# A change to a kernel

A Trainium2 kernel in raw Bass. Each change is traced through the code before it is run; then its result is given, and at the end why.

## The inputs

From the reference program:

~~~python
D_MODEL = 1024
BATCH = 1
SEQ = 512
DEPTH = 1
HEAD_DIM = 64
NA_HEADS = 8
NA_WIDTH = NA_HEADS * HEAD_DIM
NA_ROWS = 8
NA_COLS = 16
GRID_W = 64
DIL_PAIRS = ((128, 1), (512, 4), (2048, 16))
NB_GROUPS = len(DIL_PAIRS)
NB_HEADS_PER_GROUP = 4
NB_HEADS = NB_GROUPS * NB_HEADS_PER_GROUP
NB_WIDTH = NB_HEADS * HEAD_DIM
ALIBI_MAX_EXP = 8.0
LOCAL_QBLOCK = 64
D_FF = 2816
N_IN = 3 * NA_WIDTH + 3 * NB_WIDTH + 2 * D_MODEL
NORM_EPS = 1e-6
ATTN_SCALE = HEAD_DIM ** -0.5
DEPTH_2 = 2
PLE_DIM = 256
ROPE_THETA = 10000.0
EPS = 1e-6
NEG_INF = -1e30
A_HEADS = 8
A_KV_GROUPS = 2
A_CMP_LEN = 32
A_CMP_STRIDE = 16
A_CMP_HIDDEN = 256
A_SEL_LEN = 64
A_TOPK = 16
A_WINDOW = 512
A_Q_CHUNK = 128
A_FORCE_BONUS = 1e4
B_HEADS = 8
B_KV_HEADS = 2
B_WINDOW = 128
B_BLOCK = 128
C_HEADS = 8
C_Q_RANK = 256
C_KV_RANK = 256
C_NOPE = 64
C_ROPE = 32
C_V = 64
C_Q_BLOCK = 128
D_FF_2 = int(math.ceil(8 * D_MODEL / 3 / 256)) * 256
A_Q = A_HEADS * HEAD_DIM
A_KV = A_KV_GROUPS * HEAD_DIM
def setup_inputs(seed=0):
    out = dict(first_inputs(seed))
    for name, value in second_inputs(seed + 1).items():
        if name != "x":
            out[name + "_2"] = value
    return out
def setup_inputs(seed=0):
    import zlib
    import numpy as np
    out = dict(_drawn_inputs(seed))
    spreads = {}
    factors = {'ffn2_post_g': 3.46,
     'mix_norm_2': 4.234,
     'a_cmp_pos_k_2': 8.0,
     'b_sinks_2': 8.0,
     'c_q_norm_2': 8.0,
     'c_kv_norm_2': 8.0,
     'ple_norm_2': 7.033}
    for name, (base, spread) in spreads.items():
        noise = np.random.default_rng([zlib.crc32(name.encode()), seed]).standard_normal(out[name].shape)
        drawn = base * np.exp(spread * noise) if base else spread * noise
        out[name] = jnp.asarray(drawn.astype(out[name].dtype))
    for name, factor in factors.items():
        out[name] = (out[name] * factor).astype(out[name].dtype)
    return out
~~~

## The kernel

This version passes the check below. Parts that the changes do not touch are left out, as marked.

~~~python
from contextlib import ExitStack
import numpy as np
import concourse.bass as bass
from concourse import mybir
F32 = mybir.dt.float32
F32R = mybir.dt.float32r
I32 = mybir.dt.int32
ALU = mybir.AluOpType
ACT = mybir.ActivationFunctionType
AX = mybir.AxisListType.X
T = 512
DM = 1024
KC = 8
# ... lines 14 to 36 left out
LANDINGS = ([f"w{i}" for i in range(NRAW)] + [f"x{i}" for i in range(KC)] + ["g", "c"]
            + [f"m{i}" for i in range(NMISC)] + [f"h{i}" for i in range(NSWAP)] + [f"o{i}" for i in range(KC)])
# ... lines 39 to 69 left out
class Lane:
# ... lines 71 to 76 left out
    def wait_ge(self, *events):
        for ev in events:
            if ev is None or (self.dry and not isinstance(ev, list)):
                continue
            if isinstance(ev, list):
# ... lines 82 to 94 left out
class Ring:
# ... lines 96 to 108 left out
    def give(self, i, *events):
        self.free[i] = list(events)
        self.out.remove(i)
class Plan:
# ... lines 113 to 149 left out
        before = ("land", sem, self.landed[sem]) if sem in self.landed else None
# ... lines 151 to 159 left out
    def lay(self):
# ... lines 161 to 165 left out
        self.xT = t([128, KC, T], 0)
        self.hT = t([128, 2, KC, T], 16 * K, F32R)
        self.fT = t([128, KC, T], 16 * K)
# ... lines 169 to 172 left out
        self.gn = t([128, len(GAINS), KC], o)
        self.gcn = t([128, 8], o + 416)
        self.gh = t([128, 2, KC], o + 448)
# ... lines 176 to 190 left out
        self.acc_tok = None
# ... lines 192 to 201 left out
    def stream(self, ahead, on=("act", "dve")):
        u = len(self.units) - 1
        self.step("stream", load_to=u + ahead + 2, split_to=u + ahead, on=on)
# ... lines 205 to 213 left out
    def dense4(self, names, xs):
        got = [self.OB.take() for _ in names]
        us = [self.unit(name, m, 0, K, ahead=3 - k) for k, (name, m) in enumerate(names)]
        order = [(c, k) for c in range(KC - 2) for k in range(4)] + [(c, k) for k in range(4) for c in (KC - 2, KC - 1)]
        n = self.step("dense4", banks=[g[1] for g in got], bts=[g[2] for g in got], us=us, order=order,
                      xs=[xs(c) for c in range(KC)], load_to=us[3][0] + 4, split_to=us[3][0] + 2)
        self.stage()
        return [(g[0], g[1], (n, "pe", k)) for k, g in enumerate(got)]
    def turned(self):
        fs = list(self.turns)
        self.turns.clear()
        for fn in fs:
            fn()
    def stage(self):
        if self.queue:
            self.queue.pop(0)()
            if not self.factor_due:
                for fn in reversed(self.late):
                    fn()
                self.late.clear()
        self.turned()
    def split(self, hi, lo, src, *t):
        n = self.step("split", hi=hi, lo=lo, src=src, t=list(t))
        return [(n, "a"), (n, "d")]
    def square_in(self, src, first, *t, on="pool"):
        if first:
            n = self.step("square", src=src, q=None, f=self.acc_free, t=list(t))
            return (n, "a"), (n, "a")
        i, q, f = self.tmp.take()
        n = self.step("square", src=src, q=q, f=f, t=list(t), acc_t=self.acc_tok, on=on)
        self.tmp.give(i, (n, "p"))
        return (n, "p"), (n, "a")
    def rms(self, width, tok, dst, free, n=4, squares=(), summed=None):
        got, held = [], []
        summed = [] if summed is None else summed
        def first():
            b, bank, bt = self.PB.take()
            s = self.step("var", bank=bank, bt=bt, tok=tok, cols=n, width=width, v_free=self.v_free,
                          accs=squares or [[self.acc]])
            summed.append((s, "pe"))
            if not squares:
# ... lines 255 to 269 left out
    def gained(self, gi, c, *t):
        n = self.step("gain", gi=gi, c=c, t=list(t))
        return [(n, "a"), (n, "d")]
    def factor(self, n=4, behind=0):
        first, second, got = self.rms(DM, self.acc_tok, self.rstd[:], self.vec_now(), n=n)
# ... lines 275 to 284 left out
    def down(self, name, nk, xs, post, early=False, at=()):
        for m in range(KC):
# ... lines 287 to 289 left out
            parts = [(name, m, c0 * 128, list(range(c0, min(c0 + 8, nk)))) for c0 in range(0, nk, 8)]
            b, bank, tok = self.dense(parts, xs)
            if m == KC - 1 and early:
                self.stream(3)
            self.PB.give(b, *post(m, bank, tok))
    def add_post(self, free):
        ft = []
        def post(m, bank, tok):
            self.acc_tok, r = self.square_in(bank[:], m == 0, tok, on="dve" if m == KC - 1 else "pool")
# ... lines 299 to 340 left out
    def postnorm(self, gain, ft, xt, gi, product, store, n=4):
        first, second, got = self.rms(DM, self.acc_tok, self.rstd[:], self.vec_now())
        self.stream(4, on=("act",))
# ... lines 344 to 350 left out
        self.stream(4, on=("dve",))
        pt = product(3)
        store(3)
        new, ht = [], []
# ... lines 355 to 358 left out
        for c in range(KC):
            i, h, s = nxt
            b = (self.step("added", c=c, h=h, t=[(s, "h"), xt[c]]), "d")
            self.tmp.give(i, b)
            if c < KC - 1:
                nxt = normed(c + 1)
            ht.append(self.gained(gi, c, b, pt))
            new.append(b)
        for c in range(KC):
            self.acc_tok, r = self.square_in(self.xT[:, c, :], c == 0, new[c], on="dve")
            new[c] = [new[c], r]
        self.factor(n, behind=1)
        return new, ht
    def ffn(self, name, ht, hook=None, wide=False):
# ... lines 373 to 375 left out
        def gate_up(works, free):
            ws = []
            for j, ring, bg, g, tg, bu, u_, tu in works:
                i, s, f = self.tmp.take()
                ie, e1, fe = self.tmp.take()
                ws.append(dict(j=j, g=g, tg=tg, u=u_, tu=tu, s=s, f=f, e=e1, fe=fe, hi=hid[:, 0, j, :], lo=hid[:, 1, j, :],
                               slots=(i, ie)))
            n = self.step("swiglu", ws=ws, r=self.rf_tok, free=free)
            for W, (j, ring, bg, g, tg, bu, u_, tu) in zip(ws, works):
# ... lines 385 to 390 left out
        if wide:
            r = self.dense4([(name + "_g", 0), (name + "_u", 0), (name + "_g", 1), (name + "_u", 1)], self.hs(ht))
            j0 = 2
        for j in range(j0, FC):
            two = self.dense([(name + "_g", j, 0, list(range(8)))], self.hs(ht)) + self.dense(
                [(name + "_u", j, 0, list(range(8)))], self.hs(ht))
# ... lines 397 to 403 left out
    def attend(self, slots, fill=()):
# ... lines 405 to 408 left out
        for s in range(n + 2):
# ... lines 410 to 458 left out
            back, self.behind = self.behind, []
            for f in back:
# ... lines 461 to 483 left out
    def gates(self, name, ms, H):
        def one(m):
            ring = self.OB if self.inside and len(self.OB.out) + self.unopened < 3 else self.PB
            b, bank, tok = self.dense([(name, m, 0, list(range(8)))], H, ring=ring)
            def tangent():
                i, s, f = self.tmp.take()
                n = self.step("sigmoid", g=bank, tg=tok, s=s, f=f, r=self.rf_tok)
# ... lines 491 to 498 left out
    def batches(self, us):
# ... lines 500 to 511 left out
        return [list(two) for two in zip(*halves)]
# ... lines 513 to 522 left out
    def project(self, name, m, xs, dst, free, view=lambda a: a, M=128):
        return self.evacuate(self.PB, *self.dense([(name, m, 0, list(range(8)))], xs, M), dst, free, view=view, M=M)
# ... lines 525 to 535 left out
    def tokens_first(self, name, ncol, per, xs, dst, free, toks_of=None, nk=8, by=None):
# ... lines 537 to 539 left out
        for k0 in range(0, nk, per):
            u, wh, wl = self.unit(name, 0, k0 * ncol, per * ncol)
            ws = []
            for j in range(per):
                xh, xl, xt = xs(k0 + j)
                ws.append(dict(k=k0 + j, wh=wh[:, j * ncol:(j + 1) * ncol], wl=wl[:, j * ncol:(j + 1) * ncol], xt=xt,
# ... lines 546 to 553 left out
    def go(self):
# ... lines 555 to 560 left out
        xt = [self.landing(f"x{c}") for c in range(KC)]
# ... lines 562 to 565 left out
        ht = []
        for c in range(KC):
            ht.append(self.gained(0, c, xt[c]))
            if c == 0:
                self.step("stream", load_to=-1, split_to=0, on=("act", "dve"))
            self.acc_tok, r = self.square_in(self.xT[:, c, :], c == 0, xt[c])
        self.factor()
        xs = self.ffn("f1", ht, hook=self.rope_tables())
# ... lines 574 to 577 left out
        xt, ht = self.postnorm(lambda c: self.gh[:, 0, c:c + 1], ft, xt, 2, product, store)
        H = self.hs(ht)
# ... lines 580 to 726 left out
        mg = tile([128, 2, KC, T], RA + 40 * K, F32R)
        xs = self.merge(mg, fr, [
            ("ga", 0, [("bra", 0, list(range(4)))], lambda c: (oa[:, 0, c, :], oa[:, 1, c, :], oa_t)),
            ("gb", 0, [("brb", 0, list(range(6)))], lambda c: (ob[:, 0, c, :], ob[:, 1, c, :], ob_t[c]))], 4,
# ... lines 731 to 735 left out
        self.down("wo", KC, xs, post, early=True, at=((1, fetch), (4, halves)))
        xt, ht = self.postnorm(lambda c: self.gn[:, 3, c:c + 1], ft, xt, 4, product, store)
        xs = self.ffn("f2", ht, wide=True)
# ... lines 739 to 742 left out
        xt, ht = self.postnorm(lambda c: self.gh[:, 1, c:c + 1], ft, xt, 6, product, store)
        for L in range(2):
            xt, ht = self.layer(L, xt, ht)
        first, second, got = self.rms(DM, self.acc_tok, self.rstd[:], self.vec_now())
        first()
        second()
        for c in range(KC):
            i, h, f = tmp.take()
            n = self.step("final", c=c, h=h, f=f, r=got[0], t=xt[c])
# ... lines 752 to 788 left out
    def merge(self, mg, fr, branches, group, hooks=None, view=None):
        toks = [None] * KC
        back = Ring([self.tile([128, T], self.RA + (80 + 2 * i) * K) for i in range(4)])
        back.free = [[fr] for _ in range(4)]
        order = [(m0, n, m) for m0 in range(0, KC, group) for n in range(len(branches)) for m in range(m0, m0 + group)]
        got = []
        def fetch(j):
            if j < len(order):
                _, n, m = order[j]
                at, stored = self.gate_at[branches[n][0], branches[n][1] + m]
                i, g, f = back.take()
# ... lines 800 to 803 left out
        for j, (m0, n, m) in enumerate(order):
# ... lines 805 to 822 left out
            back.give(i, d)
# ... lines 824 to 839 left out
        before = ("land", sem, self.landed[sem]) if sem in self.landed else None
# ... lines 841 to 858 left out
    def layer(self, L, xt, ht):
# ... lines 860 to 862 left out
        H = self.hs(ht)
        fr = self.now()
        s_ = str(L)
# ... lines 866 to 882 left out
        def latents():
            summed = []
            low = tile([128, 4, T], RA + 24 * K)
            squares = [low[:, m, :] for m in range(4)]
            toks = [(self.step("copied", dst=squares[m], src=cf[:, m, :], t=[ct[m], fr], square=True), "a") for m in range(4)]
            first, second, got = self.rms(256, toks, rs2[:, 0, :], fr, squares=[squares[0:2], squares[2:4]], summed=summed)
            def last():
# ... lines 890 to 893 left out
                for m in range(4):
                    i, h, f = tmp.take()
                    k = self.step("scaled", h=h, src=cf[:, m, :], g=self.gcn[:, 4 * L + m:4 * L + m + 1], factor=rs2[:, m // 2, :],
# ... lines 897 to 905 left out
        def roped(name, m, dst, fr=fr, then=None):
            b, bank, tok = self.dense([(name, m, 0, list(range(8)))], H)
# ... lines 908 to 918 left out
        if L == 0:
# ... lines 920 to 927 left out
        def kpe():
            b, bank, tok = self.dense([("kpe" + s_, 0, 0, list(range(8)))], H)
# ... lines 930 to 1018 left out
        s_t = self.load(snk, D["sinks"][L], fr)
# ... lines 1020 to 1063 left out
        w2_t = self.load(w2[:], D["w2"][L], fr)
        p_t = self.load(pos[:], D["cpos"][L], fr)
# ... lines 1066 to 1068 left out
        def keys(kv):
# ... lines 1070 to 1080 left out
            else:
                b, bank, tok = self.dense([("kc" + s_, 1, 0, list(range(8)))], H)
# ... lines 1083 to 1162 left out
                    def cmp_scores(qt=qt):
                        b, bank, bt = OB.take()
                        i, S, f = tmp.take()
                        n = self.step("cmp_score", qt=qt, bank=bank, bt=bt, qq=qq, qt_=qt_, kcm=kcm, kc_t=kc_t, S=S, f=f,
                                      sgs=sgs, sgt=sgt)
                        OB.give(b, (n, "b"))
                        cmp_[qt] = (i, S, (n, "d"))
                    def cmp_turn(qt=qt):
                        i, S, d = cmp_[qt]
                        b, bank2, bt = PB.take()
                        ip, PT, f = tmp.take()
                        n = self.step("cmp_turn", S=S, t=d, bank=bank2, bt=bt, PT=PT, f=f)
                        tmp.give(i, (n, "pe"))
                        PB.give(b, (n, "d"))
                        cmp_[qt] = (ip, PT, (n, "d"))
                    def cmp_values(qt=qt):
                        ip, PT, d = cmp_[qt]
                        ob_ = OB.take()
                        n = self.step("cmp_value", PT=PT, t=d, bank=ob_[1], bt=ob_[2], bd=bd, vc_t=vc_t)
                        tmp.give(ip, (n, "pe"))
                        obk[qt] = ob_
                    def opn(kind=kind, h=h, f_=cmp_values):
                        if h == 0 and kind == 0:
                            f_()
                    def post(qt=qt, kind=kind, h=h, f_=cmp_scores, g_=cmp_turn):
                        if h == 0 and kind == 0:
                            g_(qt)
                        if h == 0 and kind == 1 and qt < 3:
                            f_(qt + 1)
                    if qt == 0 and kind == 0 and h == 0:
                        first_scores = cmp_scores
                    def done(tok, es, qt=qt, kind=kind, h=h):
                        if h != 7 or kind == 0:
                            return
                        w_ = self.split_out(oa, obk[qt][1], qt, tok)
                        OB.give(obk[qt][0], *w_)
                        oa_t.extend(w_)
                    def gate(n, qt=qt, kind=kind, h=h):
                        c = 3 * h + kind + 1
                        return sgs[:, qt, c:c + 3 * (n - 1) + 1:3], sgt
                    us.append(causal_units(
                        lambda h=h, qt=qt, p0=p0: qq[p0:p0 + 64, h % 4, qt * 128:(qt + 1) * 128],
                        lambda qt=qt, p0=p0, kk=kk: kk[p0:p0 + 64, 0:(qt + 1) * 128],
                        lambda h=h, kkt=kkt: [qt_[h % 4], kkt],
                        lambda h=h, qt=qt, kind=kind: [va[:, j, kind * 128 + (h // 4) * 64:kind * 128 + (h // 4) * 64 + 64]
                                                       for j in range(qt + 1)],
                        lambda: v_t, h, qt, 0.125, col, open=opn, post=post, done=done, most=4, add=True, gate=gate,
                        sms=columns(S_SM, col, 1), rss=columns(S_RS, col, 1),
                        o=lambda qt=qt, h=h: half_out(obk[qt][1], h), ot=lambda qt=qt: obk[qt][2]))
        opened[13]()
        first_scores()
        opened[14]()
        at = {1: 15, 4: 16, 7: 17, 10: 18, 13: 19, 16: 20, 19: 21, 22: 22, 23: 23}
        self.attend(self.batches(us), [[opened[at[i]]] if i in at else None for i in range(24)])
        fr = self.now()
        mg = tile([128, 2, KC, T], RA + 48 * K, F32R)
        r4 = list(range(4))
        xs = self.merge(mg, fr, [
            ("gate" + s_, 16, [("br2c" + s_, 0, r4)], lambda c: (oc[:, 0, c, :], oc[:, 1, c, :], oc_t)),
            ("gate" + s_, 8, [("br2b" + s_, 0, r4)], lambda c: (ob[:, 0, c, :], ob[:, 1, c, :], ob_t)),
            ("gate" + s_, 0, [("br2a" + s_, 0, r4)], lambda c: (oa[:, 0, c, :], oa[:, 1, c, :], oa_t))], 2)
        def residual(gi, xt):
            new, ht = [], []
            def post(m, bank, tok):
                n = self.step("plus", m=m, bank=bank, t=[tok, xt[m]])
                d = (n, "d")
                w_ = self.gained(gi, m, d)
                self.acc_tok, r = self.square_in(self.xT[:, m, :], m == 0, d)
                ht.append(w_)
                new.append([d, r, w_])
                return [d]
            return post, new, ht
        post, xt, ht = residual(7 + 3 * L, xt)
        self.down("wo2" + s_, KC, xs, post)
        self.factor()
        xs = self.ffn("f3" + s_, ht)
        post, xt, ht = residual(8 + 3 * L, xt)
        self.down("f3" + s_ + "_d", FC, xs, post)
        self.factor()
        H = self.hs(ht)
# ... lines 1243 to 1249 stand in the diff
                back[m] = (i, o, self.load(o[:], D["embeds"][8 * L + m], f, self.embedded[L, m]))
        def gate(m, bg, gb, tg):
            i, s, f = tmp.take()
            io, o, to = back[m]
            k = self.step("gated", g=gb, tg=tg, o=o, to=to, s=s, f=f, r=self.rf_tok, sum=None)
            PB.give(bg, (k, "g"))
# ... lines 1256 to 1263 stand in the diff
            bring(m + 2)
            bg, gb, tg = self.dense([("plg" + s_, m, 0, list(range(8)))], H)
            if L == 0 and m == 3:
# ... lines 1267 to 1283 stand in the diff
            self.factor()
        return xt, ht
S_NM, S_SM, S_RS = 0, 32, 64
WINDOWS = (0, 8, 24, 32)
def head_out(bank, h):
    return bank[64 * (h % 2):64 * (h % 2) + 64, (h // 2) * 128:(h // 2) * 128 + 128]
def half_out(bank, h):
    return bank[64 * (h // 4):64 * (h // 4) + 64, (h % 4) * 128:(h % 4) * 128 + 128]
def perm_tile(a, g, t):
    if g == 0:
        return a[:, t * 128:(t + 1) * 128]
    return a.rearrange("p (l r) -> p r l", r=4)[:, t, :]
def by_residue(a, g, t):
    if g > 0:
        return a[:, t * 128:(t + 1) * 128]
    return a.rearrange("p (r l) -> p l r", r=4)[:, 32 * t:32 * t + 32, :]
def perm_all(a, g):
    return a if g == 0 else a.rearrange("p (l r) -> p r l", r=4)
def residues(stm, bank, g, t):
    src = bank[0:4, 0:256].rearrange("p (k c) -> p k c", k=2)
    if g > 0:
        return [(stm[32 * t:32 * t + 4, 2 * g:2 * g + 2, :], src)]
    return [(stm[32 * r:32 * r + 4, 0:2, 32 * t:32 * t + 32], src[:, :, r:r + 125:4]) for r in range(4)]
def tensor(e, P):
    pe = e.eng
    def three(o, wh, wl, xh, xl, start, stop):
        pe.matmul(o, wh, xh, start=start, stop=False)
        pe.matmul(o, wh, xl, start=False, stop=False)
        return pe.matmul(o, wl, xh, start=False, stop=stop)
    for s in P.steps:
        kind, n = s["kind"], s["n"]
        if kind == "here":
            e.here((n, "pe"))
        elif kind == "dense":
            e.wait_ge(s["bt"])
            for i, (u, tiles) in enumerate(s["parts"]):
                if u is not None:
                    e.wait_ge(("hi", u), ("lo", u))
                for j, (wh, wl, xh, xl, xt) in enumerate(tiles):
                    e.wait_ge(xt)
                    end = j == len(tiles) - 1
                    ins = three(s["bank"], wh, wl, xh, xl, i == 0 and j == 0, end and i == len(s["parts"]) - 1)
                    if end:
                        e.then_inc(ins, "sums", ("used", u), (n, "pe"))
        elif kind == "dense4":
            for c, k in s["order"]:
                u = s["us"][k][0]
                xh, xl, xt = s["xs"][c]
                e.wait_ge(("hi", u), ("lo", u), xt, s["bts"][k])
                wh, wl = (w[:, c * 128:(c + 1) * 128] for w in s["us"][k][1:])
                ins = three(s["banks"][k][:], wh, wl, xh, xl, c == 0, c == KC - 1)
                if c == KC - 1:
                    e.then_inc(ins, "sums", ("used", u), (n, "pe", k))
        elif kind == "tokens":
            u = s["u"]
            e.wait_ge(("hi", u), ("lo", u))
            for i, w in enumerate(s["ws"]):
                e.wait_ge(w["xt"])
                first, last = w["k"] == 0, w["k"] == s["nk"] - 1
                for t in range(4):
                    e.wait_ge(s["bts"][t])
                    o = s["outs"][t]
                    pe.matmul(o, w["hh"][t], w["wh"], start=first, stop=False)
                    pe.matmul(o, w["hh"][t], w["wl"], start=False, stop=False)
                    ins = pe.matmul(o, w["hl"][t], w["wh"], start=False, stop=last)
                    if t == 3 and i == len(s["ws"]) - 1:
                        e.then_inc(ins, "sums", ("used", u), (n, "pe", t))
                    elif last:
                        e.then_inc(ins, "sums", (n, "pe", t))
        elif kind == "var":
            e.wait_ge(s["bt"], s["tok"], P.one_tok)
            for k, accs in enumerate(s["accs"]):
                for c in range(s["cols"]):
                    for i, acc in enumerate(accs):
                        a = acc[:, c * 128:(c + 1) * 128] if c < 4 else acc[:, c - 4:c - 4 + 509:4]
                        ins = pe.matmul(s["bank"][:, 4 * k + c:4 * k + c + 1], a, P.ones[:, 0:1], start=i == 0,
                                        stop=i == len(accs) - 1)
            e.then_inc(ins, "stats", (n, "pe"))
        elif kind == "rstd":
            e.wait_ge(s["bt"], (n, "d"), P.one_tok)
# ... lines 1364 to 1463 left out
def scalar(e, P):
# ... lines 1465 to 1474 left out
    for s in P.steps:
# ... lines 1476 to 1480 left out
        elif kind == "stream":
            if "act" in s["on"]:
# ... lines 1483 to 1494 left out
        elif kind == "gain":
            e.wait_ge(s["t"], P.g_tok)
            gi, c = s["gi"], s["c"]
            e.then_inc(act.activation(P.hT[:, 0, c, :], P.xT[:, c, :], ACT.Copy, scale=P.gn[:, gi, c:c + 1]), "acts", (n, "a"))
        elif kind == "square":
# ... lines 1500 to 1561 left out
        elif kind == "copied":
            e.wait_ge(s["t"])
            e.then_inc(act.activation(s["dst"], s["src"], ACT.Square if s.get("square") else ACT.Copy), "acts", (n, "a"))
# ... lines 1565 to 1585 left out
def vector(e, P):
# ... lines 1587 to 1597 left out
    for s in P.steps:
# ... lines 1599 to 1609 left out
        elif kind == "stream":
            if "dve" in s["on"]:
                rests(s)
        elif kind == "square":
            if s["q"] is not None and s["on"] == "dve":
                e.wait_ge((n, "a"), s["acc_t"])
                vec(dve.tensor_tensor(P.acc[:], P.acc[:], s["q"][:], ALU.add), (n, "p"))
        elif kind == "gain":
            gi, c = s["gi"], s["c"]
            e.wait_ge((n, "a"), s["t"], P.g_tok)
            vec(dve.scalar_tensor_tensor(P.hT[:, 1, c, :], P.xT[:, c, :], P.gn[:, gi, c:c + 1], P.hT[:, 0, c, :].bitcast(F32),
# ... lines 1621 to 1639 left out
        elif kind == "added":
            x = P.xT[:, s["c"], :]
            e.wait_ge(s["t"])
            vec(dve.tensor_tensor(x, x, s["h"][:], ALU.add), (n, "d"))
        elif kind == "swiglu":
            for w in s["ws"]:
                e.wait_ge(w["tg"], w["f"], s["r"])
# ... lines 1647 to 1737 left out
        elif kind == "gated":
            x = s["s"]
            e.wait_ge(s["tg"], s["r"], s["f"])
# ... lines 1741 to 1743 left out
        elif kind == "sigmoid":
            e.wait_ge(s["tg"], s["r"], s["f"])
# ... lines 1746 to 1871 left out
        elif kind == "plus":
            x = P.xT[:, s["m"], :]
            e.wait_ge(s["t"])
            vec(dve.tensor_tensor(x, x, s["bank"][:], ALU.add), (n, "d"))
        elif kind == "ple":
            x = P.xT[:, s["m"], :]
            e.wait_ge(s["t"])
            vec(dve.scalar_tensor_tensor(x, s["s"][:], 0.5, x, ALU.mult, ALU.add), (n, "d"))
        elif kind == "final":
            c = s["c"]
            e.wait_ge(s["f"], s["r"], s["t"])
            vec(dve.scalar_tensor_tensor(s["h"][:], P.xT[:, c, :], P.gn[:, 12, c:c + 1], P.rstd[:], ALU.mult, ALU.mult), (n, "d"))
def gpsimd(e, P):
    pool = e.eng
    for s in P.steps:
# ... lines 1887 to 1892 left out
        elif kind == "square":
            if s["q"] is not None and s["on"] == "pool":
# ... lines 1895 to 1906 left out
def sync(e, P):
# ... lines 1908 to 1916 left out
    for s in P.steps:
        kind, n = s["kind"], s["n"]
        if kind == "begin":
            sp.dma_start(P.gn[:], P.D["gains"]).then_inc(e.sems["g"], 16)
            for c in range(KC):
                sp.dma_start(P.xT[:, c, :], P.D["xT"][:, c, :]).then_inc(e.sems[f"x{c}"], 16)
# ... lines 1923 to 2028 left out
def kernel(**inputs):
# ... lines 2030 to 2033 left out
    A["xT"] = _rows(I["x"][0])
# ... lines 2035 to 2040 left out
    A["gains"] = np.ascontiguousarray(np.stack(gains).reshape(len(GAINS), KC, 128).transpose(2, 0, 1))
# ... lines 2042 to 2099 left out
    out = nc.dram_tensor("out_0", (KC, 128, T), F32, kind="ExternalOutput").ap()
# ... lines 2101 to 2104 left out
~~~

## The check

Each version is built for the chip and then run in the instruction-level simulator with its race detector on. The run must end, and the outputs must be finite and agree with the reference within bounds. A version can fail by a data race, a semaphore race, a deadlock, NaN or inf, wrong values, a read of memory that it has not written, or a refusal by the build. The simulator fills memory that was never written with NaN and refuses most reads of bytes that still belong to an earlier tile.

## Change 1, to the kernel above

~~~diff
--- before.py
+++ after.py
@@ -1243,7 +1243,11 @@
         fr = self.now()
         if L == 0:
             fetch, halves, product, store = self.embed(1, 4, RA, RA + 8 * K, fr, raw_at=RA + 16 * K)
-        new, back = [], {}
+        new, back, due, ht = [], {}, [], []
+        def squares():
+            for f in due:
+                f()
+            due.clear()
         def bring(m):
             if m < KC:
                 i, o, f = tmp.take()
@@ -1256,8 +1260,11 @@
             tmp.give(io, (k, "o"))
             n = self.step("ple", m=m, s=s, t=[(k, "o"), xt[m]])
             tmp.give(i, (n, "d"))
-            self.acc_tok, r = self.square_in(self.xT[:, m, :], m == 0, (n, "d"), on="dve" if m == KC - 1 else "pool")
-            new.append([(n, "d"), r])
+            new.append([(n, "d")])
+            def square():
+                self.acc_tok, r = self.square_in(self.xT[:, m, :], m == 0, (n, "d"), on="dve" if m == KC - 1 else "pool")
+                new[m].append(r)
+            due.append(square)
         bring(0)
         bring(1)
         for m in range(KC):
@@ -1267,17 +1274,21 @@
                 fetch()
             if L == 0 and m == 5:
                 halves()
+            squares()
             if L == 0 and m == KC - 1:
                 for j in range(4):
                     product(j)
+                ht = [self.gained(9, c, new[c], tg) for c in range(3)]
             if self.factor_due:
                 self.late.append(lambda a=(m, bg, gb, tg): gate(*a))
             else:
                 gate(m, bg, gb, tg)
         xt = new
-        ht = []
+        if L == 1:
+            squares()
         if L == 0:
-            ht = [self.gained(9, c, xt[c], tg) for c in range(KC)]
+            ht += [self.gained(9, c, xt[c], tg) for c in range(3, KC)]
+            squares()
             xt = [[a, b] for a, b in zip(xt, ht)]
             for j in range(4):
                 store(j)
~~~

### Trace

1. The diff, hunk by hunk.
- Hunk 1: `new, back = [], {}` becomes `new, back, due, ht = [], {}, [], []`. `squares()` runs and then clears the closures in `due`.
- Hunk 2: in `gate`, `new.append([(n, "d"), r])` becomes `new.append([(n, "d")])`. The `square_in` call moves into `square()`, which later does `new[m].append(r)`. It touches `xT[:, m, :]`, one `tmp` slot, `acc` and `acc_tok`.
- Hunk 3a: `squares()` is called in each trip, after the `plg` dense and before `gate`.
- Hunk 3b: for L == 0 at m == 7, the gains for c = 0, 1, 2 are planned before gate 7. They write `hT[:, 0, c, :]` and `hT[:, 1, c, :]`.
- Hunk 3c: after the loop, L == 1 calls `squares()`. L == 0 plans the gains for c = 3..7, then calls `squares()`, then builds `xt` from `zip(xt, ht)`.

2. Does `square` bind the right `m` and `n`? Both belong to the frame of one `gate(m, bg, gb, tg)` call: `m` is its parameter and `n` is set by `n = self.step("ple", ...)`. Each closure has its own frame, so the outer loop variable is not read. The inner `self.acc_tok, r = ...` makes `r` local to `square`. This closes.

3. Which squares have run at each trip, taking the usual path where `gate` is called directly?
- Trip m = 1: `squares()` runs square 0, then gate 1 queues square 1.
- Trip m = 4: square 3 runs, then gate 4 queues square 4.
- Trip m = 7: square 6 runs, then gains 0, 1, 2 are planned, then gate 7 queues square 7.
- After the loop with L == 0: gains 3..7 are planned, and only then does square 7 run.

If gate 0 is put in `self.late`, `stage` runs it inside a later dense. If that is the dense of m = 1, the following `squares()` picks up square 0, and the order is still 0, 1, 2. How many trips stay late depends on `factor`, whose remaining lines are left out. Two late gates would run in reverse and would already misorder `new` before the change.

4. Are the early gains safe against the reads of `hT` by the projections? `H = self.hs(ht)` feeds every `plg` dense, and the gains overwrite `hT`. Each early gain passes `tg` from the dense of m = 7. PE posts it by `e.then_inc(ins, "sums", ("used", u), (n, "pe"))` on the last matmul. The Trainium skill's TensorE page says that matmuls start and complete in program order, so that token covers the reads of dense 0..7. The previous code used the same token value. The overwrite is ordered.

5. Do gains 0..2 wait on something not yet produced? Their `new[c]` holds the `ple` token and the square's `r` for c = 0..2, all from steps before these gains. Dense 7 is planned earlier too, and it does not depend on gate 7. ACT and DVE can reach gate 7 after them. No cycle here.

6. What does gain 7 wait for? The call is `self.gained(9, c, xt[c], tg)` with `xt = new`. In `gained` the step is made by `self.step("gain", gi=gi, c=c, t=list(t))`. `t` is the tuple `(new[7], tg)`, and `list(t)` copies only the outer level. The step therefore stores `[new[7], tg]`, where the first item is the same list object that `new` holds.

At that moment `new[7] == [(n_ple7, "d")]`. Then `squares()` runs square 7:
- `square_in` plans a step with a larger number, say s7, and returns `(n, "p"), (n, "a")`, so `r = (s7, "a")`.
- `new[7].append(r)` extends the very list inside gain 7's `t`.

The engine programs are written from the finished plan: `for s in P.steps:` in `scalar` and `vector`. So gain 7 is emitted with `t = [[(n_ple7, "d"), (s7, "a")], tg]`.

7. Is the appended token honoured at emission? `scalar` has `elif kind == "gain": e.wait_ge(s["t"], P.g_tok)`. `wait_ge` has a branch for `isinstance(ev, list)`, and `self.dry` skips only non-list events, which shows a dry walk as well as a real one. Such a walk can give the later s7 its semaphore value before the real walk. The bodies of `step` and the rest of `wait_ge` are left out. The printed call sites show only the shallow copy in `gained`.

8. Who produces `(s7, "a")`? The `square` step's ACT half. In `vector` the DVE half waits `e.wait_ge((n, "a"), s["acc_t"])` before adding `q`, so "a" is not DVE's token. Square 7 stands after gain 7 in `P.steps`, hence after it in ACT's instruction stream. ACT therefore stops at gain 7, waiting on an increment attached to one of its own later instructions. The Trainium skill's PSUM page calls the ScalarE queue strict FIFO, so square 7 cannot pass the held gain. Nothing else posts that token.

DVE's half of gain 7 waits `(n, "a"), s["t"], P.g_tok`. It is blocked too, both by ACT's gain and by the same square. Everything behind it stops.

9. Do gains 3..6 share this fault? Square 6 ran in trip 7 and squares 3..5 earlier, so their lists already hold tokens of earlier steps. Only c = 7 is mutated after its gain. With the old code, `new[7]` held `r` when it was appended, and that square stood before all the gains.

10. The L == 1 path: `squares()` runs right after the loop and no gain captures the list before it. The later `final` step has `t=xt[c]` and runs on DVE after square 7 in plan order. No cycle there. L == 0 comes first anyway, in `for L in range(2)`.

11. The `tmp` ring: is a slot held longer? `gate` gives `io` and `i` before its closure is queued, and `square_in` takes and gives its own slot within one call. No slot is kept while a square is pending. The running sum stays ordered through `acc_t=self.acc_tok`, and it is complete before `self.factor()` on L == 0 and before the final `rms` on L == 1. These close.

12. Later overwrites of `xT[:, m, :]`: `xt = [[a, b] ...]` is built after `squares()`, and `a` contains `r` for every m. `added` waits `xt[c]`, so the square's read is protected. No race comes before the stall.

13. Weighing: the first and certain fault is in layer 0. Gain 7 holds, by the shared list, the token of square 7, which is later on the same ACT queue. It holds on every schedule. The one reservation is whether the unseen `step` copies nested lists; the printed `list(t)` does not. The forecast is a deadlock.

Verdict before the run: it deadlocks (chance of passing: 6 in 100).

### Result

The version deadlocked.

~~~text
DeadlockException: Deadlock detected!
simulate(): machine quiescent with 8 timeline(s) still parked — deadlock:
  Core 0: ACT waits for an instruction of its own.
  Core 0: ACT is stuck at I-6167 (Activation, kernel.py:1509): s_acts (Sem107) is 644 and must be >= 646. ACT I-6167 (Activation, kernel.py:1509) would add 1, but ACT is stuck at it; 297 more instructions would add to it.
  Core 0: PE is stuck at I-25041 (EventSemaphore, just before kernel.py:1321): s_acts (Sem107) is 644 and must be >= 645. ACT I-6167 (Activation, kernel.py:1509) would add 1, but ACT is stuck at it; 297 more instructions would add to it.
  Core 0: PL is stuck at I-2807 (DMACopy, kernel.py:1903): s_acts (Sem107) is 644 and must be >= 647. ACT I-6167 (Activation, kernel.py:1509) would add 1, but ACT is stuck at it; 297 more instructions would add to it.
  Core 0: SP is stuck at I-1469 (EventSemaphore, just before kernel.py:1926): s_halves (Sem105) is 375 and must be >= 376. ACT I-6180 (TensorCopy, kernel.py:1484) would add 1, but comes 8 instructions after I-6167, where ACT is stuck; 164 more instructions would add to it.
  Core 0: DVE is stuck at I-11598 (EventSemaphore, just before kernel.py:1631): s_acts (Sem107) is 644 and must be >= 645. ACT I-6167 (Activation, kernel.py:1509) would add 1, but ACT is stuck at it; 297 more instructions would add to it.
~~~

## Trying a fix

Step 6 found it, with steps 7 and 8. Line 1509 is the gain's ACT half: s_acts is 644, this gain would make 645, and its wait for 646 is square 7's "a". DVE's 645 is the gain's own. The repair must extend `new[7]` without changing the captured list.

~~~diff
--- before.py
+++ after.py
@@ -1264,5 +1264,5 @@
             def square():
                 self.acc_tok, r = self.square_in(self.xT[:, m, :], m == 0, (n, "d"), on="dve" if m == KC - 1 else "pool")
-                new[m].append(r)
+                new[m] = new[m] + [r]
             due.append(square)
         bring(0)
~~~

Gain 7 keeps a list with only its `ple` token, which is earlier work, so ACT can pass it and reach square 7. `xt` is the same outer list as `new`, so the later `zip` and layer 1 still see `r`, and later writes of `xT` wait for the square. No count or space changes. The remaining risk is a fault hidden behind the stall, in layer 1 or in left-out lines; it weighs little. Chance of passing: 92 in 100.

The patched version passed the check.

The run confirms the forecast: the stall is gone and nothing hidden showed; a chip was not tried. The patch cures the fault. It adds no wait, and keeps the deferred squares and the three early gains. Gain 7 drops only the wait for square 7, and both read `xT`. That square 7's own increment is counted in `s_acts` rests on left-out lines of `scalar`. No other printed place needs mending.

## Why change 1 failed

The rule comes from the code and from the message's first line: a wait must not name a later increment of its own queue. Before the change, `r` was in `new[7]` from the start and square 7 was planned ahead of every gain, so sharing the list did no harm. The Trainium skill's PSUM page calls ScalarE's queue strict FIFO, so a chip would hang too (not run).

The trace in hindsight. The forecast was right. Steps 6 and 8 decided it, and both hold: one saw the shared list, the other placed the token's producer behind gain 7 on ACT.

Step 7 rested on the left-out bodies of `step` and `wait_ge`. The deadlock, and the pass once the append no longer changed the captured list, settle that doubt: the nested list was not copied, and the appended token was waited for. Step 3's remark on two late gates rested on left-out lines of `factor` and stays open, though nothing in the failure depends on it. Step 9's limit to c = 7 and step 8's stall of DVE agree with the message. Step 12 names the wrong writer: the printed calls of `postnorm`, which plans `added`, all come before the layers. The next printed writer of `xT` after layer 0 is the `plus` step of layer 1, and it waits for `xt[m]`, so the conclusion of step 12 stands.

To carry over. When a change defers a step whose token is later appended to a list, check whether an earlier-planned step already holds that same list. A shallow `list(t)` lets the append add a wait on a later instruction of the same queue, or on one of another queue that itself waits for this step.
